# A change to a kernel

A Trainium2 kernel in raw Bass. Each change is traced through the code before it is run; then its result is given, and at the end why.

## The inputs

From the reference program:

~~~python
D_MODEL = 1024
BATCH = 1
SEQ = 512
DEPTH = 1
MEM_LEN = 256
N_HEADS_MLA = 8
QK_NOPE_DIM = 64
QK_ROPE_DIM = 32
QK_HEAD_DIM = QK_NOPE_DIM + QK_ROPE_DIM
V_HEAD_DIM = 64
Q_LORA_RANK = 3 * D_MODEL // 8
KV_LORA_RANK = D_MODEL // 4
MLA_WIDTH = N_HEADS_MLA * V_HEAD_DIM
CONV_WIDTH = D_MODEL // 2
CONV_K = 3
N_HEADS_MEM = 4
MEM_HEAD_DIM = 128
MEM_WIDTH = N_HEADS_MEM * MEM_HEAD_DIM
N_BRANCH = 3
ROPE_BASE = 10000.0
Q_BLOCK = 128
EPS = 1e-6
IN_SIZES = (Q_LORA_RANK, KV_LORA_RANK, QK_ROPE_DIM,
            CONV_WIDTH, CONV_WIDTH, CONV_WIDTH,
            MEM_WIDTH,
            MLA_WIDTH, CONV_WIDTH, MEM_WIDTH,
            N_BRANCH * D_MODEL)
IN_WIDTH = sum(IN_SIZES)
HEAD_DIM = 64
N_FOX_HEADS = 8
N_DIL_HEADS = 8
FOX_WIDTH = N_FOX_HEADS * HEAD_DIM
DIL_WIDTH = N_DIL_HEADS * HEAD_DIM
MIX_WIDTH = FOX_WIDTH + DIL_WIDTH
IN_WIDTH_2 = 3 * FOX_WIDTH + N_FOX_HEADS + 3 * DIL_WIDTH
DILATION_PATTERNS = ((128, 1), (512, 4), (2048, 16))
RMS_EPS = 1e-6
def setup_inputs(seed=0):
    out = dict(first_inputs(seed))
    for name, value in second_inputs(seed + 1).items():
        if name != "x":
            out[name + "_2"] = value
    return out
def setup_inputs(seed=0):
    import zlib
    import numpy as np
    out = dict(_drawn_inputs(seed))
    spreads = {}
    factors = {'q_norm_g': 5.464,
     'kv_norm_g': 4.503,
     'q_head_g': 5.471,
     'k_head_g': 5.435,
     'mem_norm_g': 4.305,
     'mem_q_g': 5.167,
     'mem_k_g': 5.284,
     'conv_b': 3.089,
     'norm1_g_2': 4.041,
     'b_forget_2': 50.408,
     'norm2_g_2': 2.898}
    for name, (base, spread) in spreads.items():
        noise = np.random.default_rng([zlib.crc32(name.encode()), seed]).standard_normal(out[name].shape)
        drawn = base * np.exp(spread * noise) if base else spread * noise
        out[name] = __import__('jax').numpy.asarray(drawn.astype(out[name].dtype))
    for name, factor in factors.items():
        out[name] = (out[name] * factor).astype(out[name].dtype)
    return out
~~~

## The kernel

This version passes the check below. Parts that the changes do not touch are left out, as marked.

~~~python
from contextlib import ExitStack
import numpy as np
import concourse.bass as bass
from concourse import mybir
F32 = mybir.dt.float32
F32R = mybir.dt.float32r
BF16 = mybir.dt.bfloat16
U32 = mybir.dt.uint32
I32 = mybir.dt.int32
ALU = mybir.AluOpType
ACT = mybir.ActivationFunctionType
AX = mybir.AxisListType
P = 128
D = 1024
KD = D // P
T = 512
TB = T // P
MEM = 256
MB = MEM // P
HEADS = 8
QL, KVL = 3, 2
NOPE, ROPE = 64, 32
QKD = NOPE + ROPE
HALF = ROPE // 2
DH = 64
# ... lines 26 to 30 left out
DENSE = 3
TD = DENSE * P
# ... lines 33 to 46 left out
BIG = 3.0e38
# ... lines 48 to 62 left out
LOADS = []
PROJ = []
STEPS = []
# ... lines 66 to 68 left out
def build_schedule():
# ... lines 70 to 133 left out
    L = load("uv", 0, KVL * 512)
# ... lines 135 to 167 left out
        for qb in range(TB):
# ... lines 169 to 258 left out
    forget = len(PROJ) + 1
    part(forget, 0, 2)
    tile("v2", 0, 2, T)
    post("forget", 0, [tile("wf", 0, KD, 8, True)])
    for i in range(1, 8):
        tile("v2", i, 2, T)
# ... lines 265 to 277 stand in the diff
        if k0 == 0:
            load("wo2", f, KD * P)
            PROJ.append(("wo2", f, [len(LOADS) - 1]))
            TEMPS[len(PROJ) - 1] = len(TEMPS)
            POST_OF.append(None)
            first_parts[f] = len(PROJ) - 1
# ... lines 284 to 289 left out
    for j in range(ATT2):
        a = 12 + j
        for i in range(TB):
            STEPS.append(("X", a, i))
            if j + 2 < ATT2:
# ... lines 295 to 300 stand in the diff
            qk2((j + 5) // 2, (j + 5) % 2)
        if j == 12:
            out_part(0, 0, 3)
        elif j == 13:
# ... lines 305 to 355 left out
def program(nc, t_in, out):
    build_schedule()
    ctx = ExitStack()
    with ctx:
        def sem(name):
            return ctx.enter_context(nc.semaphore(name))
# ... lines 362 to 364 left out
        def place(name, off, shape, dt):
            with nc.sbuf_tensor(name + "_before", [P, off], F32) if off else ExitStack():
                with nc.sbuf_tensor(name, [P] + shape, dt) as buffer:
                    return buffer
# ... lines 369 to 373 left out
        def region(off, n, k=None, of=None):
            at, base = of or ((low, 0) if off < LOW else (blocks, LOW))
            v = at[:, off - base:off - base + n]
            return v if k is None else v.rearrange("p (k n) -> p k n", k=k)
# ... lines 378 to 403 left out
        NW = 5
        ring = region(o, NW * 1024, NW)
        o += NW * 1024
        NE = 5
# ... lines 408 to 418 left out
        mkT_off = o
        mkT = region(o, 4 * MEM, 4)
        o += 4 * MEM
        Pb = [region(o, T), region(spare_off, T), region(spare_off + T, T), region(lists_off + T, T)]
# ... lines 423 to 429 stand in the diff
        qm1 = region(o + 3 * T, 2 * T, 2)
        mv_off = o + 3 * T
        o += 5 * T
# ... lines 433 to 435 left out
        oT_off = o
        memT = region(o + 8 * T, KD * MEM, KD)
        o += 12 * T
        R1 = o
        lat = region(o, 6 * T, 6)
        o += 6 * T
        km1_off = o
# ... lines 443 to 449 stand in the diff
        cwork = zsm
        zc = region(lists_off + 2 * T, T + 2)
        assert o <= SB, o
        yT = region(R1, 4096, KD)
# ... lines 454 to 483 left out
        U4 = place("u_tiles_split", TAIL + 4096, [4, 2, KD, P], F32R)
        U2 = place("u_split", TAIL + 4096, [2, 2, KD, P], F32R)
        U2_third = place("u_split_third", TAIL + 10240, [2, KD, P], F32R)
        V2 = [place("v_split0", TAIL + 4096, [2, 2, D], F32R), place("v_split1", HH, [2, 2, D], F32R)]
        A2 = place("a_split", TAIL + 16384, [4, 2, TD], F32R)
        rows_in = region(4096, 4 * D, 4)
        VA = region(HH + 4096, TB * T).rearrange("p (t h d) -> p t h d", t=TB, h=HEADS)
        VB = region(R1, TB * T).rearrange("p (t h d) -> p t h d", t=TB, h=HEADS)
# ... lines 492 to 497 stand in the diff
        NR = 8
        rgate = region(4096, NR * T, NR)
        yl = place("y_low", R1, [KD, T], F32R)
        ol = place("o_low", oT_off, [12, T], F32R)
        oh = (place("o_high", HH + 4096, [8, T], F32R), place("o_high_mem", PT_off, [4, T], F32R))
        craw = region(oT_off, NCONST - NKEEP)
# ... lines 504 to 511 left out
        bank = [ctx.enter_context(nc.psum_tensor(f"bank{i}", [P, T], F32)) for i in range(8)]
        pj = [bank[0], bank[1]]
# ... lines 514 to 530 left out
        s_init2 = sem("second_block_buffers_set")
        s_w = [sem(f"weights_in_slot{i}") for i in range(NW)]
        s_proj = sem("projections_done")
        s_evac = sem("projections_evacuated")
        s_post = sem("post_steps_done")
# ... lines 536 to 560 left out
        s_W = sem("probabilities_normalised")
        s_X = sem("probabilities_transposed")
        s_Ph = sem("probability_high_parts")
        s_ct = sem("counts_transposed")
# ... lines 565 to 570 stand in the diff
        s_rc = sem("scalar_chain")
        s_sk = sem("subkeys_loaded")
        s_cos = sem("angles_ready")
        s_qs = sem("key_scores_done")
# ... lines 575 to 623 left out
        pi = {(k, i): n for n, (k, i, _) in enumerate(PROJ)}
        evacuated = [not (kind == "v2" and i % 4 < 3) for kind, i, _ in PROJ]
        def ev(n):
            return sum(evacuated[:n + 1])
# ... lines 628 to 651 left out
        for L, (kind, _, _) in enumerate(LOADS):
# ... lines 653 to 655 left out
        post_no = {s[1:3]: s[4] for s in STEPS if s[0] == "post"}
# ... lines 657 to 702 left out
        ROW_BANKS = (2, 7, 3, 4)
# ... lines 704 to 723 left out
        def _(sp):
            for c in range(4):
                sp.dma_start(xT[:, 2 * c:2 * c + 2, :], t_in["xT"][:, 2 * c:2 * c + 2, :]).then_inc(s_x[c], 16)
                if c == 0:
                    sp.dma_start(const, t_in["const"][:, 0:NKEEP]).then_inc(s_const, 16)
                    sp.dma_start(cols, t_in["cols"]).then_inc(s_par, 16)
            def weights(L):
                kind, i, n = LOADS[L]
                if L >= NW:
# ... lines 733 to 735 left out
                    else:
                        sp.wait_ge(s_proj, last_use[L - NW] + 1)
                if kind == "uq":
                    w = ring[:, L % NW, 0:n].rearrange("p (k m) -> p k m", m=P)
                    rows = t_in[kind][i].rearrange("p (k m) -> p k m", m=QKD)
                    for m0, m1, c in ((0, 0, QKD), (QKD, NOPE + HALF, HALF), (QKD + HALF, NOPE, HALF)):
                        sp.dma_start(w[:, :, m0:m0 + c], rows[:, :, m1:m1 + c]).then_inc(s_w[L % NW], 16)
                    return
                sp.dma_start(ring[:, L % NW, 0:n], t_in[kind][i]).then_inc(s_w[L % NW], 16)
# ... lines 745 to 747 left out
            def keep_r(j):
                n = KEPT_R[j]
                slot = TEMPS[n] % NE
                sp.wait_ge(s_evac, ev(n))
                sp.dma_start(raw_r[j], ebuf[:, slot, :]).then_inc(s_rkept[slot], 16)
            def r_back(j):
# ... lines 754 to 757 left out
                else:
                    sp.wait_ge(s_post, post_no[("rb", j - NR)])
                sp.dma_start(rgate[:, j % NR, :], raw_r[j]).then_inc(s_rback[j % NR], 16)
# ... lines 761 to 767 stand in the diff
                if 0 <= L - first_br - 2 < 3 * KD:
                    r_back(L - first_br - 2)
                if NW <= L < NW + NKEYS // 4:
                    zero_gates(L - NW)
                if L == NW - 1:
                    sp.dma_start(craw, t_in["const"][:, NKEEP:NCONST]).then_inc(s_raw, 16)
                    sp.dma_start(pos_i[NOPE:QKD, :], t_in["pos"].to_broadcast([ROPE, T])).then_inc(s_pos, 16)
                    sp.dma_start(memT, t_in["memT"]).then_inc(s_mem, 16)
                    sp.wait_ge(s_par, 16)
                    for p0, p1 in ((NOPE, NOPE + HALF), (NOPE + HALF, NOPE)):
                        sp.dma_start(col("bf", 0, p0, p0 + HALF),
                                     t_in["cols"][p1:p1 + HALF, COLS["qh"]:COLS["qh"] + 1],
                                     allow_slow_non_contiguous=True).then_inc(s_swap, 16)
                if LOADS[L][:2] == ("wq", 3):
                    sp.wait_ge(s_proj, pi[("wo2", KD - 1)] + 1)
                    sp.dma_start(sk, t_in["sk"]).then_inc(s_sk, 16)
            def load_u(e, slot):
                at_least(sp, s_ulo, e - 3)
                sp.dma_start(UR[:, slot, :], t_in["uT"][bass.ds(e, 1)].rearrange("s p n -> p (s n)"))\
# ... lines 787 to 840 left out
            sp.dma_start(gf, t_in["gf"].to_broadcast([P, D])).then_inc(s_gf, 16)
# ... lines 842 to 851 left out
        def _(pool):
# ... lines 853 to 855 left out
            def low_weights(u):
                kind, _, loads = PROJ[UNITS[u]]
# ... lines 858 to 861 left out
                if buffers_set[0]:
                    pool.wait_ge(s_init2, buffers_set[0])
                nc.gpsimd.tensor_tensor(flat(u, 1)[:, 0:n], ring[:, loads[0] % NW, 0:n],
                                        flat(u, 0)[:, 0:n].bitcast(F32), ALU.subtract).then_inc(s_wlo, 1)
# ... lines 866 to 881 stand in the diff
                if tb == 0 and k % TOPK == 0:
                    pool.wait_ge(s_tk, h + 1)
                if h and k % TOPK == 0:
# ... lines 885 to 890 left out
            for s in STEPS:
# ... lines 892 to 894 left out
                elif s[0] == "proj":
                    for u in split_after.get(s[1], []):
                        kind, i, _ = PROJ[UNITS[u]]
# ... lines 898 to 900 left out
                elif s[0] == "mem_squares":
# ... lines 902 to 905 left out
                    dst = mm_ if k else total
                    nc.gpsimd.tensor_tensor(dst, memT[:, k, :], memT[:, k, :], ALU.mult).then_inc(s_msq, 1)
# ... lines 908 to 912 left out
                    second_block_buffers(lows)
                elif s[0] == "key_biases":
                    for j in range(4):
# ... lines 916 to 922 stand in the diff
                nc.gpsimd.indirect_dma_start(rows_in[:, k % 4, :], None, v_rows,
                                             bass.IndirectOffsetOnAxis(ap=row_no[:, k:k + 1], axis=0))\
                    .then_inc(s_row[k % 4], 16)
# ... lines 926 to 937 left out
            v_rows = t_in["v"].rearrange("a b d -> (a b) d")
# ... lines 939 to 952 left out
        def _(pe):
            mm = nc.tensor.matmul
# ... lines 955 to 958 left out
            def proj(n, part=None):
                kind, i, loads = PROJ[n]
                k_begin = begun.get(n, 0)
                k_end = part[1] if part else KD
                if part:
# ... lines 964 to 969 stand in the diff
                    pe.wait_ge(s_wlo, unit[n] + 1)
                else:
                    for L in loads:
                        pe.wait_ge(s_w[L % NW], arrives[L])
                ps = pj[n % 2]
                w = ring[:, loads[0] % NW, :]
                def run(nk, m, rhs, N=T):
                    for k in range(k_begin, min(k_end, nk)):
                        last = mm(ps[0:m, 0:N], w[:, k * m:(k + 1) * m], rhs(k),
                                  start=(k == 0), stop=(k == nk - 1))
                    return last
                def split(m, nk=KD):
# ... lines 982 to 985 left out
                    for k in range(k_begin, min(k_end, nk)):
# ... lines 987 to 990 left out
                        for j, (part, x) in enumerate(((0, high), (0, x_low[:, t, :]), (1, high))):
                            last = mm(ps[0:m, :], flat(u, part)[:, k * m:(k + 1) * m], x,
                                      start=(k == 0 and j == 0), stop=(k == nk - 1 and j == 2))
                    return last
                def values():
# ... lines 996 to 1000 left out
                    for tb in range(TB):
# ... lines 1002 to 1006 left out
                        for k in range(2):
# ... lines 1008 to 1010 left out
                            for j, (part, x) in enumerate(((0, hh), (0, hl), (1, hh))):
                                last = mm(bank[3 + tb][:, :], x[:, t, tb * P:(tb + 1) * P],
# ... lines 1013 to 1017 left out
                def tok(lhs, nk, chunk):
                    for k in range(nk):
                        L = loads[k // chunk]
                        last = mm(ps[:, :], lhs(k), ring[:, L % NW, (k % chunk) * T:(k % chunk + 1) * T],
# ... lines 1022 to 1025 left out
                if kind == "v2":
                    last = values()
                elif kind in SPLIT:
                    last = split(8 if kind == "wf" else QKD if kind == "kpe" else P, 4 if kind == "br" else KD)
                elif kind == "uq":
                    pe.wait_ge(s_norm, norm_no["ql"])
                    last = run(QL, P, lambda k: lat[:, k, :])
                elif kind == "uk":
                    pe.wait_ge(s_norm, norm_no["kvl"])
                    last = run(KVL, NOPE, lambda k: lat[:, QL + k, :])
                elif kind == "uv":
                    pe.wait_ge(s_norm, norm_no["kvl"])
                    last = tok(lambda k: lat[:, QL + k, i * P:(i + 1) * P], KVL, KVL)
                elif kind == "mk":
                    pe.wait_ge(s_norm, norm_no["mem"])
                    last = run(KD, P, lambda k: memT[:, k, :], N=MEM)
                elif kind == "mv":
                    pe.wait_ge(s_norm, norm_no["mem"])
                    last = tok(lambda k: memT[:, k, i * P:(i + 1) * P], KD, 2)
                if not part:
                    last.then_inc(s_proj, 1)
            def sum_squares(key, k):
                nk, width, N = norm_shape(key)
# ... lines 1049 to 1055 left out
            def rows_transposed(dh, tb, to):
                for k in range(4):
                    last = nc.tensor.transpose(to[:, k * P:(k + 1) * P], xT[:, 4 * dh + k, tb * P:(tb + 1) * P], ident)
                return last
            def norm(key):
                nk = norm_shape(key)[0]
                if key == "mem":
# ... lines 1063 to 1065 left out
                    mm(ax[i % 2][:, 0:MEM], ones, dtmp[:, 0:MEM], start=True, stop=True).then_inc(s_aux, 1)
                    return
                if key in sums:
# ... lines 1069 to 1071 left out
                    mm(ax[i % 2][:, :], ones, rs, start=True, stop=False)
                    if key == "h2":
                        pe.wait_ge(s_post, post_no[("res2", 3)])
# ... lines 1075 to 1077 left out
                    mm(ax[i % 2][:, :], ones, sq[:, j % NQ, :], start=False, stop=True).then_inc(s_aux, 1)
# ... lines 1079 to 1084 left out
            def rope():
# ... lines 1086 to 1088 left out
                mm(ax[i % 2][0:QKD, :], rot[0:QKD, 0:QKD], lat[0:QKD, 5, :], start=True, stop=True).then_inc(s_aux, 1)
            def operands(a):
                if a < HEADS:
# ... lines 1092 to 1098 stand in the diff
                    if was[0] == "S":
                        pe.wait_ge(s_E, s_no[was[1:]])
                    else:
                        pe.wait_ge(s_Ph, x_no[was[1:]])
                return tile_bank[step]
            def S(a, qb):
                q, k, K = operands(a)
                if qb == 0:
# ... lines 1107 to 1109 left out
                        pe.wait_ge(s_norm, norm_no[f"mk{a - HEADS}"])
                    else:
                        p = (a - 12) // 2
# ... lines 1113 to 1122 stand in the diff
                    last = mm(ps[:, 0:N], idb, msd[:, T - N:T], start=False, stop=True)
                last.then_inc(s_S, 1)
            def X(a, kb):
                if kb == 0:
                    pe.wait_ge(s_W, w_no[(a, TB - 1)])
                ps = score_bank(("X", a, kb))
                for qb in range(q0(a, kb) // P, TB):
                    last = nc.tensor.transpose(ps[:, qb * P:(qb + 1) * P], probabilities(a, qb)[:, kb * P:(kb + 1) * P], ident)
                last.then_inc(s_X, 1)
            def PV(a, kb):
# ... lines 1133 to 1137 left out
                if kb == 0 and a in (0, HEADS, 12, 20):
                    last_v = {0: ("uv", TB - 1), HEADS: ("mv", MB - 1), 12: ("v2", 3), 20: ("v2", 7)}[a]
                    pe.wait_ge(s_evac, ev(pi[last_v]))
                c0, nk, slot = q0(a, kb), n_keys(a), (x_no[(a, kb)] - 1) % 4
                if a >= 12:
                    r0 = DH * (a % 2)
                    v = (VA if a < 20 else VB)[:, kb, (a - 12) % 8, :]
                    mm(ob[r0:r0 + DH, c0:T], v, (PT, PT_odd)[a % 2][:, kb, c0:T],
# ... lines 1146 to 1152 left out
                mm(ob[:, c0:T], v, PT[:, slot, c0:T], start=(kb == 0), stop=(kb == nk - 1)).then_inc(s_PV, 1)
            def counts():
                pe.wait_ge(s_raw, 16)
                c = CN["cnt"] - NKEEP
                for m in range(4):
                    last = nc.tensor.transpose(ob[:, (3 - m) * P:(4 - m) * P], craw[:, c + m * P:c + (m + 1) * P],
# ... lines 1159 to 1161 left out
            for s in STEPS:
# ... lines 1163 to 1178 left out
                elif s[0] == "keys":
# ... lines 1180 to 1190 left out
                    for tb in range(TB):
                        last = mm(bank[3 + i % 4][:, tb * P:(tb + 1) * P], pq[:, i % 4, tb * P:(tb + 1) * P],
# ... lines 1193 to 1195 left out
            for tb in range(2, TB):
                last = rows_transposed(1, tb, bank[ROW_BANKS[tb]])
            last.then_inc(s_hx, 1)
            pe.wait_ge(s_evac, ev(len(PROJ) - 1))
            def hidden(e, slot):
                pe.wait_ge(s_ulo, e + 1)
                at_least(pe, s_gelu, e - 1)
                for k in range(KD):
                    for w, x in ((0, hh), (0, hl), (1, hh)):
                        last = mm(bank[slot % 2][:, :], U4[:, slot, w, k, :], x[:, k, :],
# ... lines 1206 to 1237 left out
        def _(act):
# ... lines 1239 to 1263 left out
            def evac(n):
# ... lines 1265 to 1277 left out
                ps = pj[n % 2]
                if n in TEMPS:
                    j = TEMPS[n]
                    dst = ebuf[:, j % NE, :]
# ... lines 1282 to 1287 left out
                    if kind == "gate" or (kind == "conv" and i % 4 == 3):
                        A(dst, ps[:, :], ACT.Silu).then_inc(s_evac, 1)
                    elif kind == "wf":
                        A(dst[0:8, :], ps[0:8, :], ACT.Identity, bias=col("bf", 0, 0, 8)).then_inc(s_evac, 1)
                    else:
                        nc.scalar.copy(dst, ps[:, :]).then_inc(s_evac, 1)
                elif kind == "lat":
                    nc.scalar.copy(lat[:, i, :], ps[:, :]).then_inc(s_evac, 1)
                elif kind == "kpe":
                    nc.scalar.copy(lat[0:QKD, 5, :], ps[0:QKD, :]).then_inc(s_rc, 1)
                    chain[0] += 1
                    act.wait_ge(s_rc, chain[0])
                    nc.scalar.copy(lat[0:ROPE, 5, :], ps[NOPE:QKD, :]).then_inc(s_evac, 1)
                elif kind == "uq":
                    nc.scalar.copy(qm1[0:QKD, i % 2, :], ps[0:QKD, :])
                    if i:
                        act.wait_ge(s_turn, i)
                    nc.scalar.copy(rtmp[NOPE:QKD, :], ps[QKD:P, :]).then_inc(s_evac, 1)
                    if i == 0:
                        act.wait_ge(s_evac, ev(pi[("kpe", 0)]))
                    nc.scalar.copy(km1[NOPE:QKD, i % 2, :], lat[0:ROPE, 5, :])
                elif kind == "uk":
                    nc.scalar.copy(km1[0:NOPE, i % 2, :], ps[0:NOPE, :]).then_inc(s_evac, 1)
                elif kind == "uv":
                    src = ps[:, :].rearrange("p (h d) -> p h d", h=HEADS)
                    nc.scalar.copy(VA[:, i], src).then_inc(s_evac, 1)
                elif kind == "gate":
                    A(memgate[:, i - 4, :], ps[:, :], ACT.Silu).then_inc(s_evac, 1)
                elif kind == "qm":
                    nc.scalar.copy(mq[:, i, :], ps[:, :]).then_inc(s_evac, 1)
                elif kind == "mk":
                    nc.scalar.copy(mkT[:, i, :], ps[:, 0:MEM]).then_inc(s_evac, 1)
                elif kind == "mv":
                    nc.scalar.copy(mv[:, i, :], ps[:, :]).then_inc(s_evac, 1)
                elif kind == "qk2":
# ... lines 1323 to 1329 stand in the diff
                    ins.then_inc(s_evac, 1)
                else:
                    assert kind == "wq"
                    if i >= 4:
                        act.wait_ge(s_qs, i - 3)
                    nc.scalar.copy(pq[:, i % 4, :], ps[:, :]).then_inc(s_evac, 1)
            def high_weights(u):
                kind, _, loads = PROJ[UNITS[u]]
                n = unit_size(u)
                L = loads[0]
                act.wait_ge(s_w[L % NW], arrives[L])
                if came_before[UNITS[u]] is not None:
                    act.wait_ge(s_proj, came_before[UNITS[u]] + 1)
                nc.scalar.copy(flat(u, 0)[:, 0:n], ring[:, L % NW, 0:n]).then_inc(s_whi, 1)
# ... lines 1344 to 1352 left out
            def squares(key, parts=None):
                nk, width, N = norm_shape(key)
                rows = min(width, P)
                for k in parts or range(nk):
                    j = sq0[key] + k
                    if key == "x":
                        act.wait_ge(s_x[k // 2], 16)
                        src = xT[:, k, :]
                    elif key == "x2":
                        act.wait_ge(s_post, post_no[("res", k)])
                        src = xT[:, k, :]
                    elif key == "h2":
                        act.wait_ge(s_post, post_no[("res2", k)])
                        src = xT[:, k, :]
                    elif key == "ql":
                        act.wait_ge(s_evac, ev(pi[("lat", k)]))
                        src = lat[:, k, :]
                    elif key == "kvl":
                        act.wait_ge(s_evac, ev(pi[("lat", QL + k)]))
                        src = lat[:, QL + k, :]
                    elif key.startswith("mq"):
                        act.wait_ge(s_evac, ev(pi[("qm", int(key[2:]))]))
                        src = mq[:, int(key[2:]), :]
                    elif key.startswith("mk"):
                        act.wait_ge(s_evac, ev(pi[("mk", int(key[2:]))]))
                        src = mkT[:, int(key[2:]), :]
                    else:
                        h = int(key[1:])
                        act.wait_ge(s_evac, ev(pi[("u" + key[0], h)]))
                        src = (qm1 if key[0] == "q" else km1)[0:QKD, h % 2, :]
# ... lines 1383 to 1385 left out
            def norm(key):
                nk, width, N = norm_shape(key)
# ... lines 1388 to 1412 left out
            def E(a, qb):
# ... lines 1414 to 1419 left out
                N, c = (qb + 1) * P if a >= 12 else n_keys(a) * P, 4 * (a % 2) + qb
# ... lines 1421 to 1437 left out
            def forget(n):
                act.wait_ge(s_fmag, 1)
                link(A(zsm[0:8, 1, :], zsm[0:8, 1, :], ACT.Exp))
                A(zsm[0:8, 1, :], zsm[0:8, 1, :], ACT.Ln, bias=1.0).then_inc(s_fch, 1)
# ... lines 1442 to 1446 left out
            for s in STEPS:
                if s[0] == "proj":
                    evac(s[1])
                    waiting += split_after.get(s[1], [])
                    if PROJ[s[1]][0] != "qk2" or PROJ[s[1]][1] < 5:
                        while waiting and waiting[0] != unit[pi[("wq", 2)]]:
                            high_weights(waiting.pop(0))
                elif s[0] == "sigmoid":
# ... lines 1455 to 1458 left out
                    A(rgate[:, j % NR, :], rgate[:, j % NR, :], ACT.Sigmoid, bias=col("bg", j)).then_inc(s_sig, 1)
# ... lines 1460 to 1471 left out
                elif s[0] == "X":
                    high_probs(s[1], s[2])
                    if s[2] == 1:
                        while waiting:
# ... lines 1476 to 1481 stand in the diff
                            act.wait_ge(s_post, post_no[(("gate", "conv", "mgate")[k // 4], k % 4)])
                            if k == 0:
                                act.wait_ge(s_zero, 16 * NKEYS // 4)
                            nc.scalar.copy(oh[k // 8][:, k % 8, :], oT[:, k, :]).then_inc(s_hh, 1)
                            continue
                        if s[1] == "y":
                            act.wait_ge(s_post, post_no[("rb", 3 * k + 2)])
                            act.wait_ge(s_proj, last_x + 1)
                        else:
                            act.wait_ge(s_O, O_no[12 + 2 * k + 1])
                            act.wait_ge(s_proj, pi[("qk2", ATT2 - 1)] + 1)
                        nc.scalar.copy(hh[:, k, :], (yT if s[1] == "y" else oT)[:, k, :]).then_inc(s_hh, 1)
                elif s[0] == "high_h":
                    for k in range(KD):
# ... lines 1496 to 1499 left out
                        nc.scalar.copy(hh[:, k, :], hT[:, k, :]).then_inc(s_hh, 1)
                        if s[1] == "h2" and k >= TB:
                            act.wait_ge(s_hx0, TB)
                            nc.scalar.copy(xT[:, k - TB, :], bank[3 + k - TB][:, :]).then_inc(s_hxc, 1)
                    if s[1] == "x":
                        high_weights(2)
                elif s[0] == "keys":
# ... lines 1507 to 1510 left out
                    nc.scalar.copy(sc[:, i, :], bank[3 + i % 4][:, :]).then_inc(s_qe, 1)
            def high_u(e, slot):
                act.wait_ge(s_u[slot], (e - slot) * 4 + 16)
                at_least(act, s_hid, e - 3)
                nc.scalar.copy(U4[:, slot, 0].rearrange("p k e -> p (k e)"), UR[:, slot, :]).then_inc(s_uhi, 1)
# ... lines 1516 to 1588 left out
        def _(dve):
# ... lines 1590 to 1606 left out
            def norm(key):
# ... lines 1608 to 1612 left out
                for k in range(nk):
# ... lines 1614 to 1632 left out
                    elif key[0] == "q":
# ... lines 1634 to 1636 left out
                        dst = src = q[0:NOPE, :]
                        g, r = col("qh", 0, 0, NOPE), rs[0:NOPE, :]
                    else:
                        k_ = km1[:, int(key[1:]) % 2, :]
                        V.tensor_tensor(k_[NOPE:QKD, :], lat[NOPE:QKD, 5, :], rs[NOPE:QKD, :], ALU.mult)
                        dst = src = k_[0:NOPE, :]
                        g, r = col("kh", 0, 0, NOPE), rs[0:NOPE, :]
                    ins = V.scalar_tensor_tensor(dst, src, g, r, ALU.mult, ALU.mult)
# ... lines 1645 to 1654 left out
            def low_part(key, k):
                src, low, high = {"b": (oT, ol, oh[k // 8][:, k % 8, :]), "y": (yT, yl, hh[:, k % 8, :]),
# ... lines 1657 to 1669 left out
            def angles():
# ... lines 1671 to 1679 left out
                for which, dst in ((0, t1), (1, t2)):
# ... lines 1681 to 1691 left out
                    V.tensor_scalar(dst, dst, 3.1415925, -3.1415925, ALU.min, ALU.max).then_inc(s_cos, 1)
            def rope():
# ... lines 1694 to 1697 left out
                half, both = col("bf", 0, NOPE, NOPE + HALF), col("bf", 0, NOPE, QKD)
                link(V.tensor_scalar(half, half, -1.0, None, ALU.mult))
                link(V.tensor_scalar(both, both, QKD ** -0.5, None, ALU.mult))
                dve.wait_ge(s_evac, ev(pi[("kpe", 0)]))
                V.tensor_scalar(x, x, col("kh", 0, NOPE, QKD), None, ALU.mult).then_inc(s_kpe, 1)
# ... lines 1703 to 1707 left out
                link(V.tensor_scalar(cosT[R, :], cosT[R, :], col("qh", 0, NOPE, QKD), None, ALU.mult))
                link(V.tensor_scalar(sinT[R, :], sinT[R, :], col("bf", 0, NOPE, QKD), None, ALU.mult))
# ... lines 1710 to 1712 left out
            def turn(h):
                R = slice(NOPE, QKD)
                x = qm1[R, h % 2, :]
                dve.wait_ge(s_evac, ev(pi[("uq", h)]))
                link(V.tensor_tensor(rtmp[R, :], rtmp[R, :], sinT[R, :], ALU.mult))
# ... lines 1718 to 1723 stand in the diff
                c = 4 * (a % 2) + qb
                V.tensor_reduce(nmx[:, c:c + 1], tile_bank[("S", a, qb)][:, 0:N], AX.X, ALU.max, negate=True).then_inc(s_max, 1)
            def normalise(a, qb):
                dve.wait_ge(s_E, s_no[(a, qb)])
                N = (qb + 1) * P if a >= 12 else n_keys(a) * P
                c = 4 * (a % 2) + qb
                p, total, inverse = probabilities(a, qb)[:, 0:N], rsum[:, c:c + 1], rinv[:, c:c + 1]
                if a >= 20:
                    link(V.scalar_tensor_tensor(p, p, 1.0, cnt[:, T - N:T], ALU.mult, ALU.mult, accum_out=total))
                link(V.reciprocal(inverse, total))
                V.tensor_scalar(p, p, inverse, None, ALU.mult).then_inc(s_W, 1)
            def O(a):
# ... lines 1736 to 1739 left out
                r0 = DH * (a % 2)
                end(V.tensor_copy(oT[r0:r0 + DH, a // 2, :], ob[r0:r0 + DH, :]), s_O, "s_O")
            def post(kind, i, ns):
                for n in ns:
                    dve.wait_ge(s_evac, ev(n))
# ... lines 1745 to 1757 left out
                    end(V.tensor_tensor(oT[:, 4 + i, :], w[:, 0, :], g, ALU.mult), s_post, "s_post")
                elif kind == "gate":
                    dve.wait_ge(s_O, HEADS)
                    end(V.tensor_tensor(oT[:, i, :], oT[:, i, :], e[0], ALU.mult), s_post, "s_post")
# ... lines 1762 to 1764 left out
                    end(V.tensor_tensor(oT[:, 8 + i, :], oT[:, 8 + i, :], memgate[:, i, :], ALU.mult), s_post, "s_post")
# ... lines 1766 to 1770 left out
                        end(V.tensor_tensor(yT[:, f, :], r, e[0], ALU.mult), s_post, "s_post")
                    else:
                        link(V.tensor_tensor(dtmp, r, e[0], ALU.mult))
                        end(V.tensor_tensor(yT[:, f, :], yT[:, f, :], dtmp, ALU.add), s_post, "s_post")
                    dve.wait_ge(s_post, post_no[("rb", i)])
                elif kind in ("res", "res2"):
                    end(V.tensor_tensor(xT[:, i, :], xT[:, i, :], e[0], ALU.add), s_post, "s_post")
                else:
# ... lines 1779 to 1782 left out
                    V.scalar_tensor_tensor(z1, z, 0.0, z0, ALU.min, ALU.subtract).then_inc(s_fmag, 1)
# ... lines 1784 to 1787 left out
                    end(V.tensor_tensor_scan(z2, z1, z0, 0.0, ALU.mult, ALU.add), s_post, "s_post")
            for s in STEPS:
# ... lines 1790 to 1805 left out
                    normalise(s[1], s[2])
                elif s[0] == "O":
                    O(s[1])
                elif s[0] == "post":
# ... lines 1810 to 1815 stand in the diff
                                U4[:, slot, 0].rearrange("p k e -> p (k e)").bitcast(F32),
                                ALU.subtract).then_inc(s_ulo, 1)
            def sorted_half(i):
                dve.wait_ge(s_qe, i + 1)
                b = sc[:, i, :].rearrange("p (t k) -> p t k", t=TB)
                for tb in range(TB):
                    ins = V.max(tva[:, tb, i, 0:8], b[:, tb, :])
                link(ins)
                for tb in range(TB):
                    ins = V.max_index(tia[:, tb, i, 0:8], tva[:, tb, i, 0:8], b[:, tb, :])
                link(ins)
                for tb in range(TB):
                    ins = V.match_replace(b[:, tb, :], tva[:, tb, i, 0:8], b[:, tb, :], -BIG)
                link(ins)
                yield
                for tb in range(TB):
                    ins = V.max(tva[:, tb, i, 8:16], b[:, tb, :])
                link(ins)
                for tb in range(TB):
                    ins = V.max_index(tia[:, tb, i, 8:16], tva[:, tb, i, 8:16], b[:, tb, :])
                link(ins)
            def retrieve(h):
# ... lines 1838 to 1847 left out
                for tb in range(TB):
                    ins = V.max(cs[:, tb, 0:8], ch[:, tb, :])
                link(ins)
                yield
                for tb in range(TB):
                    ins = V.max_index(ci[:, tb, 0:8], cs[:, tb, 0:8], ch[:, tb, :])
                link(ins)
                for tb in range(TB):
                    ins = V.match_replace(ch[:, tb, :], cs[:, tb, 0:8], ch[:, tb, :], -BIG)
                link(ins)
                yield
                for tb in range(TB):
                    ins = V.max(cs[:, tb, 8:16], ch[:, tb, :])
# ... lines 1861 to 1863 left out
                for tb in range(TB):
                    ins = V.max_index(ci[:, tb, 8:16], cs[:, tb, 8:16], ch[:, tb, :])
# ... lines 1866 to 1882 left out
                number, place = cbf[:, 0, :], cbf[:, 1, :]
                ks = slice(TOPK * h, TOPK * (h + 1))
                link(V.scalar_tensor_tensor(number, sel[:, 0, :], float(NKEYS), sel[:, 1, :], ALU.mult, ALU.add))
                for tb in range(TB):
                    part = slice(TOPK * tb, TOPK * (tb + 1))
                    ins = V.tensor_scalar(place[:, part], number[:, part], float(TD if tb < DENSE else P),
                                          token[:, tb % DENSE:tb % DENSE + 1], ALU.mult, ALU.add)
                link(ins)
                link(V.tensor_copy(expert_lists[:, 0:DENSE, ks].bitcast(U32),
                                   place[:, 0:TOPK * DENSE].rearrange("p (t k) -> p t k", t=DENSE)))
                link(V.tensor_copy(row_no[:, ks], number[:, TOPK * DENSE:]))
                link(V.tensor_copy(hidden_no[:, ks], place[:, TOPK * DENSE:]))
# ... lines 1895 to 1901 left out
            def query_lows(h, place):
                for i in QUERY_LOWS.get((h, place), ()):
                    n = pi[("wq", i)]
                    u = unit[n]
                    dve.wait_ge(s_whi, u + 1)
# ... lines 1907 to 1913 stand in the diff
                ins = V.tensor_scalar(token[:, tb:tb + 1], token[:, 0:1], float(P * tb), None, ALU.add)
            link(ins)
            lows = 0
            for h in range(PEER_HEADS):
                for i, _ in enumerate(retrieve(h)):
# ... lines 1919 to 1937 left out
            def gated(j, it, slot, hid):
# ... lines 1939 to 1941 left out
                V.tensor_tensor(V2[slot // 2][:, slot % 2, 1], VR[:, slot, :], V2[slot // 2][:, slot % 2, 0].bitcast(F32),
                                ALU.subtract).then_inc(s_vlo, 1)
# ... lines 1944 to 1996 left out
def _tiles(np_, w, cols_per_tile):
    K, F = w.shape
    t = w.reshape(K // 128, 128, F // cols_per_tile, cols_per_tile).transpose(2, 1, 0, 3)
    return np_.ascontiguousarray(t).reshape(F // cols_per_tile, 128, -1)
def _rows(np_, w, per):
    K, F = w.shape
# ... lines 2003 to 2050 left out
    qk2 = _np.concatenate([_np.stack([tl(q), tl(k)], axis=1).reshape(8, 128, -1) for q, k in ((fq, fk), (dq, dk))])
# ... lines 2052 to 2081 left out
    feed, t_in = {}, {}
# ... lines 2083 to 2085 left out
        t_in[name] = nc.dram_tensor(f"in_{name}", x.shape, _mybir.dt.from_np(x.dtype), kind="ExternalInput").ap()
# ... lines 2087 to 2090 left out
~~~

## The check

Each version is built for the chip and then run in the instruction-level simulator with its race detector on. The run must end, and the outputs must be finite and agree with the reference within bounds. A version can fail by a data race, a semaphore race, a deadlock, NaN or inf, wrong values, a read of memory that it has not written, or a refusal by the build. The simulator fills memory that was never written with NaN and refuses most reads of bytes that still belong to an earlier tile.

## Change 1, to the kernel above

~~~diff
--- before.py
+++ after.py
@@ -265,13 +265,19 @@
     STEPS.append(("key_biases",))
     def qk2(p, s):
         tile("qk2", 2 * p + s, KD, P)
+    def qk_low(i):
+        STEPS.append(("qk_low", i))
     qk2(0, 0)
     qk2(0, 1)
+    qk_low(0)
+    qk_low(1)
     qk2(1, 0)
     rows(12)
+    qk_low(2)
     qk2(1, 1)
     STEPS.append(("W", 12, TB - 1))
     rows(13)
+    qk_low(3)
     qk2(2, 0)
     STEPS.append(("W", 13, TB - 1))
     def out_part(f, k0, k1):
@@ -295,6 +301,8 @@
                 STEPS.append(("S", a + 2, i))
                 if i:
                     STEPS.append(("W", a + 2, i - 1))
+            if i == 1 and j + 4 < 16:
+                qk_low(j + 4)
             if i == 2 and j % 2:
                 value_pair(a, 0, 2)
         if j + 5 < 16:
@@ -423,7 +431,7 @@
         wf_slot = TEMPS[next(n for n, p in enumerate(PROJ) if p[0] == "wf")] % NE
         Pb_odd = [ebuf[:, (wf_slot + 1 + qb) % NE, :] for qb in range(TB)]
         o += T
-        Q2 = region(o, 4 * T, 4)
+        q2_off = o
         rtmp = region(o, T)
         cosT = region(o + T, T)
         sinT = region(o + 2 * T, T)
@@ -443,7 +451,7 @@
         km1 = region(o, 2 * T, 2)
         o += 2 * T
         mq = region(o, 4 * T, 4)
-        K2 = region(o, 4 * T, 4)
+        k2_off = o
         o += 4 * T
         zsm = lists
         memgate = lat[:, 0:4, :]
@@ -492,6 +500,11 @@
         mv = region(mv_off, MB * T, MB)
         PT = region(PT_off, 4 * T, 4)
         PT_odd = region(HH + 6144, 4 * T, 4)
+        QB = place("queries_high", q2_off, [4, T], F32R)
+        QA = place("queries_stacked", oT_off + 8 * T, [4, T], F32R)
+        KA = place("keys_stacked", k2_off, [4, T], F32R)
+        KB = place("keys_low", R1 + 4 * T, [4, T], F32R)
+        key_bias_parts = place("key_bias_parts", mkT_off, [2, T], F32R)
         hh = place("h_high", HH, [KD, T], F32R)
         hl = place("h_low", 4096, [KD, T], F32R)
         B2 = [place("branch_weights0", lists_off, [2, 4 * P], F32R), place("branch_weights1", mkT_off, [2, 4 * P], F32R)]
@@ -565,6 +578,11 @@
         s_PV = sem("value_products_done")
         s_O = sem("head_outputs_done")
         s_kb = [sem(f"key_bias_in_buffer{i}") for i in range(4)]
+        s_slopes = sem("distance_penalties_loaded")
+        s_bias_high = sem("key_bias_high_parts")
+        s_bias_low = sem("key_bias_low_parts")
+        s_qk = sem("query_and_key_low_parts")
+        s_twice = [sem("second_query_copies"), sem("second_key_copies")]
         s_fmag = sem("forget_magnitudes_ready")
         s_fch = sem("forget_logs_done")
         s_d = sem("vector_chain")
@@ -761,7 +779,16 @@
             r_load = {L: i for L, (kind, i, _) in enumerate(LOADS) if kind == "r"}
             first_br = next(L for L, (kind, _, _) in enumerate(LOADS) if kind == "br")
             sp.wait_ge(s_zset, 1)
+            def second_copies(i):
+                p = i // 2 * 2 % 4
+                sp.wait_ge(s_evac, ev(pi[("qk2", i)]))
+                if i % 2:
+                    sp.dma_start(KA[DH:P, p:p + 2, :].bitcast(F32), KA[0:DH, p:p + 2, :].bitcast(F32)).then_inc(s_twice[1], 16)
+                else:
+                    sp.dma_start(QB[0:DH, p:p + 2, :].bitcast(F32), QA[0:DH, p:p + 2, :].bitcast(F32)).then_inc(s_twice[0], 16)
             for L in range(len(LOADS)):
+                if L >= NW and LOADS[L - NW][0] == "qk2":
+                    second_copies(LOADS[L - NW][1])
                 weights(L)
                 if L - NW in r_load:
                     keep_r(r_load[L - NW])
@@ -866,16 +893,20 @@
             def key_bias(j):
                 if j == 0:
                     pool.wait_ge(s_post, post_no[("forget", 0)])
+                    pool.dma_start(zsm[32:40, 2, :], t_in["bias"]).then_inc(s_slopes, 16)
+                    pool.wait_ge(s_bias_low, 2)
                     pool.wait_ge(s_init2, 1)
                 if j >= 4:
                     pool.wait_ge(s_S, s_no[(12 + j - 4, TB - 1)])
-                src = zsm[j:j + 1, 2, :] if j < 8 else t_in["bias"][j - 8:j - 7, :]
-                pool.dma_start(K2[NOPE:NOPE + 1, j % 4, :], src).then_inc(s_kb[j % 4], 16)
+                row = j if j < 8 else 32 + j - 8
+                for w in range(2):
+                    pool.dma_start(KB[NOPE + w:NOPE + w + 1, j % 4, :], key_bias_parts[row:row + 1, w, :])\
+                        .then_inc(s_kb[j % 4], 16)
             def second_block_buffers(lows):
                 pool.wait_ge(s_wlo, lows)
                 buffers_set[0] = 1
                 pool.wait_ge(s_O, 12)
-                nc.gpsimd.memset(Q2[NOPE:NOPE + 1, :, :], 1.0).then_inc(s_init2, 1)
+                nc.gpsimd.memset(QB[NOPE:NOPE + 2, :, :].bitcast(F32), 1.0).then_inc(s_init2, 1)
             gate_elements = gates.rearrange("e p (t o) -> (e p t) o", o=1)
             def scatter(tb, k):
                 h = k // TOPK
@@ -916,7 +947,7 @@
                         key_bias(j)
                 elif s[0] == "X" and 12 <= s[1] < 24 and s[2] == TB - 1:
                     key_bias(s[1] - 12 + 4)
-            pool.wait_ge(s_kb[3], 16 * 4)
+            pool.wait_ge(s_kb[3], 32 * 4)
             def row_gather(k):
                 if k >= 4:
                     pool.wait_ge(s_axpy, k - 3)
@@ -964,6 +995,8 @@
                     begun[n] = k_end
                 if n >= 2 and k_begin == 0:
                     pe.wait_ge(s_evac, ev(n - 2))
+                    if PROJ[n - 2][0] == "qk2":
+                        pe.wait_ge(s_qk, PROJ[n - 2][1] + 1)
                 if k_begin:
                     pass
                 elif kind in SPLIT:
@@ -1092,7 +1125,7 @@
                     return qm1[:, a % 2, :], km1[:, a % 2, :], QKD
                 if a < 12:
                     return mq[:, a - HEADS, :], mkT[:, a - HEADS, :], P
-                return Q2[:, (a - 12) % 4, :], K2[:, (a - 12) % 4, :], NOPE + 1
+                return QB[:, (a - 12) % 4, :], KB[:, (a - 12) % 4, :], NOPE + 2
             def score_bank(step):
                 if tile_before[step] >= 0:
                     was = tiles[tile_before[step]]
@@ -1113,10 +1146,16 @@
                         pe.wait_ge(s_cast, 4)
                         pe.wait_ge(s_init2, 1)
                         pe.wait_ge(s_evac, ev(pi[("qk2", 2 * p + 1)]))
-                        pe.wait_ge(s_kb[(a - 12) % 4], 16 * ((a - 12) // 4 + 1))
+                        pe.wait_ge(s_qk, 2 * p + 2)
+                        pe.wait_ge(s_twice[0], 16 * (p + 1))
+                        pe.wait_ge(s_twice[1], 16 * (p + 1))
+                        pe.wait_ge(s_kb[(a - 12) % 4], 32 * ((a - 12) // 4 + 1))
                 ps = score_bank(("S", a, qb))
                 N = (qb + 1) * P if a >= 12 else n_keys(a) * P
-                last = mm(ps[:, 0:N], q[0:K, qb * P:(qb + 1) * P], k[0:K, 0:N], start=True, stop=(a < 12))
+                if a >= 12:
+                    slot = (a - 12) % 4
+                    mm(ps[:, 0:N], QA[:, slot, qb * P:(qb + 1) * P], KA[:, slot, 0:N], start=True, stop=False)
+                last = mm(ps[:, 0:N], q[0:K, qb * P:(qb + 1) * P], k[0:K, 0:N], start=(a < 12), stop=(a < 12))
                 if 12 <= a < 20:
                     last = mm(ps[:, qb * P:N], idb, msf, start=False, stop=True)
                 elif a >= 20:
@@ -1323,7 +1362,7 @@
                     p, s = i // 2, i % 2
                     if i == 0:
                         act.wait_ge(s_init2, 1)
-                    dst = (Q2, K2)[s]
+                    dst = (QA, KA)[s]
                     scale = (DH ** -0.5, 1.0)[s]
                     for u in range(2):
                         ins = A(dst[0:DH, (2 * p + u) % 4, :], ps[u * DH:(u + 1) * DH, :], ACT.Copy, scale=scale)
@@ -1476,6 +1515,11 @@
                             high_weights(waiting.pop(0))
                 elif s[0] == "post" and s[1] == "forget":
                     forget(s[3][0])
+                elif s[0] == "key_biases":
+                    act.wait_ge(s_post, post_no[("forget", 0)])
+                    nc.scalar.copy(key_bias_parts[0:8, 0, :], zsm[0:8, 2, :]).then_inc(s_bias_high, 1)
+                    act.wait_ge(s_slopes, 16)
+                    nc.scalar.copy(key_bias_parts[32:40, 0, :], zsm[32:40, 2, :]).then_inc(s_bias_high, 1)
                 elif s[0] == "split":
                     for k in range(s[2], s[3]):
                         if s[1] == "b":
@@ -1718,6 +1762,18 @@
                 dve.wait_ge(s_sq, sq0[f"q{h}"] + 1)
                 link(V.tensor_tensor(x, x, cosT[R, :], ALU.mult))
                 V.tensor_tensor(x, x, rtmp[R, :], ALU.add).then_inc(s_turn, 1)
+            def qk_low(i):
+                n = pi[("qk2", i)]
+                p, of_key = i // 2, i % 2
+                dve.wait_ge(s_evac, ev(n))
+                for u in range(2):
+                    slot, src = (2 * p + u) % 4, pj[n % 2][u * DH:(u + 1) * DH, :]
+                    if of_key:
+                        ins = V.tensor_tensor(KB[0:DH, slot, :], src, KA[0:DH, slot, :].bitcast(F32), ALU.subtract)
+                    else:
+                        ins = V.scalar_tensor_tensor(QA[DH:P, slot, :], src, DH ** -0.5,
+                                                     QA[0:DH, slot, :].bitcast(F32), ALU.mult, ALU.subtract)
+                ins.then_inc(s_qk, 1)
             def S(a, qb):
                 dve.wait_ge(s_S, s_no[(a, qb)])
                 N = (qb + 1) * P if a >= 12 else n_keys(a) * P
@@ -1810,6 +1866,13 @@
                     post(s[1], s[2], s[3])
                 elif s[0] == "sum":
                     add_squares(s[1], s[2])
+                elif s[0] == "key_biases":
+                    for i, r in enumerate((slice(0, 8), slice(32, 40))):
+                        dve.wait_ge(s_bias_high, i + 1)
+                        V.tensor_tensor(key_bias_parts[r, 1, :], zsm[r, 2, :], key_bias_parts[r, 0, :].bitcast(F32),
+                                        ALU.subtract).then_inc(s_bias_low, 1)
+                elif s[0] == "qk_low":
+                    qk_low(s[1])
             def low_u(e, slot):
                 dve.wait_ge(s_uhi, e + 1)
                 V.tensor_tensor(U4[:, slot, 1].rearrange("p k e -> p (k e)"), UR[:, slot, :],
@@ -1907,7 +1970,7 @@
                     dve.wait_ge(s_wlo, u)
                     V.tensor_tensor(flat(u, 1), ring[:, PROJ[n][2][0] % NW, :], flat(u, 0).bitcast(F32), ALU.subtract)\
                         .then_inc(s_wlo, 1)
-            dve.wait_ge(s_kb[3], 16 * 4)
+            dve.wait_ge(s_kb[3], 32 * 4)
             link(V.tensor_tensor(eq[:, 0:P], ident, iota, ALU.mult))
             link(V.tensor_reduce(token[:, 0:1], eq[:, 0:P], AX.X, ALU.add))
             for tb in range(1, DENSE):
~~~

### Trace

1. Hunks in order.
- Schedule: `qk_low(i)` steps for i = 0..3 before the head loop. Inside it, `qk_low(j + 4)` runs at i == 1 for j = 0..11.
- `Q2` and `K2` become offsets `q2_off` and `k2_off`.
- New F32R buffers: `QB`, `QA` (`oT_off + 8T`), `KA`, `KB` (`R1 + 4T`) and `key_bias_parts` (`mkT_off`).
- New semaphores: `s_slopes`, `s_bias_high`, `s_bias_low`, `s_qk`, `s_twice[0..1]`.
- SP: `second_copies(i)` before `weights(L)` when load L-5 is a qk2 load.
- Pool: `key_bias` issues two DMAs per head; the memset covers rows 64 and 65 of QB.
- End waits on `s_kb[3]` become 32*4.
- PE: an `s_qk` wait when proj n-2 is qk2; S does two products.
- ACT: evacuates into QA/KA and writes high bias parts.
- DVE: `qk_low` and low bias parts.

2. Does the algebra hold? QA rows 0-63 are the high query and rows 64-127 the low query. KA holds the high key twice, so the first product is qh·kh + ql·kh. QB holds qh and ones at rows 64, 65; KB holds kl and the two bias parts. With K = NOPE + 2 = 66 the second product is qh·kl + bias. The first matmul has `start=True`, the second `start=(a < 12)` = False for a ≥ 12, and the mask matmul stops the group. Only the ql·kl term is missing, and it is tiny. This closes.

3. Placement. QA takes oT chunks 8..11. These held memory-head outputs, which are consumed before the second block. KB spans R1+4T..R1+8T, which was lat 4-5 and km1, then the tail of yT/yl. `VB = region(R1, TB * T)` ends at R1+4T, so the two do not overlap. KA keeps the offset of K2 and QB that of Q2. `key_bias_parts` is 2*512 = 1024 words, equal to mkT's 4*256, and B2[1] there served the br products, which precede wf on PE. Some later buffers sit at offsets whose values are left out.

4. Operands. SP copies bitcast both sides to F32. The Trainium skill's DMA page says a float32r destination always casts and a cast is SWDGE only, so the bitcast avoids a refused HWDGE cast. The Pool bias DMA has an F32R destination and is SWDGE, so its cast is allowed. In `qk_low` one input is PSUM and the other SBUF, so there are not two SBUF inputs in different quadrants. Start partitions of the compute operands are 0, 32 or 64. Whether the build accepts F32-typed writes into an operand later read as F32R is not stated by the Trainium skill; this stays a small risk.

5. Bias chain. Pool waits for the forget post, loads `zsm[32:40, 2, :]` (`s_slopes` 16), then waits `s_bias_low` 2. ACT writes rows 0:8, waits `s_slopes`, then writes rows 32:40. DVE follows with waits 1 and 2. No cycle appears. Rows used are 0..7 for j < 8 and 32..39 for j = 8..15, all written. `s_kb[j % 4]` gains 32 per head. Key bias j ≥ 4 waits for S of head j-4, which itself waited for its 32, so these increments stay ordered. The final count is 4 heads * 32 = 128.

6. PSUM hold. `qk_low` reads `pj[n % 2]` after `s_evac`, so ACT and DVE do not meet. Proj n waits `s_qk >= i + 1` of proj n-2. qk2 2 needs low 0, qk2 3 needs low 1 and qk2 4 needs low 2, all earlier DVE steps. In the loop, qk2 6 (end of j = 1) needs low 4 from j = 0. The last is qk2 15 (end of j = 10), which needs low 13 from j = 9. No deadlock there.

7. SP progress. If qk2 loads are consecutive, `second_copies(i)` stands before the load of qk2 i+5. It waits for evacuation i. S of pair p needs copy 2p+1, preceded only by loads whose slots held weights of qk2 2p or earlier. The lead of ACT's weight splitting would have to reach five units to close a cycle; nothing printed suggests it.

8. Reuse of slots. qk2 4 rewrites slots 0, 1 after `rows(13)`. ACT has by then passed the exponentials of heads 12 and 13, and each follows its S. DVE low parts follow DVE's own `s_S` waits. SP's copy follows the evacuation. The source of each copy is safe because S waits `s_twice` before ACT can reach the next overwrite. Data WAR closes, provided each `s_twice` wait truly means its own copy.

9. Does it? Even copies all add 16 to `s_twice[0]`. PE for pair 0 waits `s_twice[0] >= 16`, meant for copy 0. Copy 2 is issued after `sp.wait_ge(s_evac, ev(pi[("qk2", 2)]))`. The schedule is qk2(0,0), qk2(0,1), qk2(1,0), `rows(12)`, so proj qk2 2 runs on PE before S(12, 0) and its evacuation needs no `s_twice`. SP's other waits on the way are evacuation 1 and weight slots freed for qk2 0..1. Proj 2 waits `s_qk >= 1`, not copies. So copy 2 can be in flight while copy 0 is unfinished and PE stands at ≥ 16.

10. Does the shared SP queue order them? The skill's DMA page says that completion is not FIFO per issuing engine, that each engine posts its own +1, and that two in-flight DMAs sharing one semaphore can fill each other's count. A copy with 64 partitions uses 16 engines. Eight engines finished with both copies already give 16, while eight have not landed copy 0. The wait of 16 can therefore be met by different increments.

11. Later trips. Copy 4 follows evacuation 4, which is before the loop. S(14) waits 32 in j = 0, so copy 4 can mix with copy 2. Copy 6 follows evacuation at the end of j = 1, before S(16) waits 48 in j = 2. The fault repeats.

12. Odd side. Copy 3 follows evacuation 3, and proj 3 comes after `rows(12)`, where S(12) has waited `s_twice[1] >= 16`. Copy 5 follows evacuation at the end of j = 0, after S(14) waited for 32. `s_twice[1]` is ordered; only the query side is not.

13. Weighing. Algebra, bounds, slot reuse and bias counts close. The structural fault is `s_twice[0]`, first at S(12, 0): two unordered DMAs increment it under an intermediate wait. The actual schedule probably leaves copy 0 long finished, so values would likely be right and the race detector would be what objects. Forecast: a semaphore race, with the F32/F32R build rule a lesser risk.

Verdict before the run: it fails with a semaphore race (chance of passing: 33 in 100).

### Result

The version failed with a semaphore race.

~~~text
SemaphoreRace: SP (I-495) increments semaphore 172:second_query_copies from 16 to 32 and is not ordered after PE (I-6781)'s wait for it >= 16, which can be met by SP (I-487) (incremented it to 16) and also by this update: on hardware the wait may pass after either.
~~~

## Trying a fix

Steps 9 and 10 found this fault. I-487 and I-495 are SP's query copies 0 and 2 on `s_twice[0]`; I-6781 is PE's wait for 16. SP must see each earlier copy's full count before issuing the next, which covers step 11's repeats without another semaphore.

~~~diff
--- before.py
+++ after.py
@@ -782,4 +782,6 @@
             def second_copies(i):
                 p = i // 2 * 2 % 4
+                if i >= 2:
+                    sp.wait_ge(s_twice[i % 2], 16 * (i // 2))
                 sp.wait_ge(s_evac, ev(pi[("qk2", i)]))
                 if i % 2:
~~~

Before copy i, exactly i // 2 copies have been issued on its semaphore, so the new wait needs all their increments. The next increment is then ordered after everything PE's wait counts, on both sides. The wait depends only on DMAs already issued, so it closes no cycle. What remains is a fault hidden behind the first, such as a buffer overlap at a left-out offset or values out of bounds; a pass is more likely. Chance of passing: 82 in 100.

The patched version passed the check.

The pass confirms that the race is gone; a chip did not run the patched version. The patch cures the fault: on the query side SP now issues a copy, and the loads behind it, only after the previous query copy has landed. The key-side wait repeats an order that is already there, by step 12, and no run tested it alone. "SP must see" is too strong: a semaphore per pair parity, with PE's counts adjusted, is another place to mend.

## Why change 1 failed

The deciding rule is on the Trainium skill's DMA page: two DMAs in flight must not share a semaphore under an intermediate wait. Before the change there were no second copies; the key-bias DMAs, which share `s_kb`, wait for `s_S` of the head four earlier. A chip is exposed too, since S could read unlanded rows of `QB[0:DH]`; wrong numbers there were not run.

The trace in hindsight. The forecast was right, by the right cause. Steps 9 and 10 decided it.

Step 8 is false for the query side where it says "The source of each copy is safe because S waits `s_twice`". Its "Data WAR closes" carries a condition, and that condition fails for the query side, as step 9 finds. Step 6 is false where it says that the last such wait is that of qk2 15: the two projections after qk2 15 have qk2 14 and 15 as n-2 and wait for low parts 14 and 15. Those come in j = 10 and 11, before `out_part` at j = 12, so its conclusion of no deadlock stands.

Step 7's lead of ACT's splitting rested on left-out lines. The failing result did not settle that; the run had got past the build, which settles step 4's doubt about F32 writes into F32R operands for this check. The patched version keeps both and passed, which settles step 7's too for this check. Step 12 holds by the printed schedule, but no run tested it: the message named only the query side, and the patched version adds a wait on the key side as well.

To carry over. When a change adds DMAs that share one semaphore with waits at intermediate counts, check for each wait that the next DMA on that semaphore cannot be issued until the waiter has passed or the counted DMAs have fully landed; a producer that runs one item ahead of its waiter, in a prologue or in a loop, is one place to look.
